# A change to a kernel

A Trainium2 kernel in raw Bass. Each change is traced through the code before it is run; then its result is given, and at the end why.

## The inputs

From the reference program:

~~~python
D_MODEL = 1024
BATCH = 1
SEQ = 256
DEPTH = 2
CHUNK = 64
BRANCH_W = 512
N_BRANCH = 3
EPS = 1e-6
SG_BLOCK = 128
SG_GROUPS = 4
SG_GROUP_W = BRANCH_W // SG_GROUPS
MLA_HEADS = 8
MLA_NOPE = 64
MLA_ROPE = 32
MLA_QK = MLA_NOPE + MLA_ROPE
MLA_V = 64
MLA_Q_RANK = 256
MLA_KV_RANK = 128
ROPE_THETA = 10000.0
Q_BLOCK = 128
GLA_HEADS = 4
GLA_DK = 64
GLA_DV = 128
GLA_GATE_RANK = 16
GLA_TAU = 16.0
SPLITS = (BRANCH_W, BRANCH_W, BRANCH_W,
          MLA_Q_RANK, MLA_KV_RANK, MLA_ROPE, MLA_HEADS * MLA_V,
          GLA_HEADS * GLA_DK, GLA_HEADS * GLA_DK, GLA_HEADS * GLA_DV,
          GLA_GATE_RANK, GLA_HEADS * GLA_DV,
          N_BRANCH * D_MODEL)
IN_COLS = sum(SPLITS)
DEPTH_2 = 1
HEAD_DIM = 64
GRID_W = 64
N_MEM = 256
NA_HEADS = 6
NA_WIN_ROWS = 8
NA_WIN_COLS = 16
ML_HEADS = 4
ML_CHUNK = 64
GDN_HEADS = 6
GDN_CHUNK = 64
CONV_K = 5
N_DIR = 2
XA_HEADS = 4
XA_HEAD_DIM = D_MODEL // XA_HEADS
D_FF = 4 * D_MODEL
NA_WIDTH = NA_HEADS * HEAD_DIM
def setup_inputs(seed=0):
    out = dict(first_inputs(seed))
    for name, value in second_inputs(seed + 1).items():
        if name != "x":
            out[name + "_2"] = value
    return out
def setup_inputs(seed=0):
    import zlib
    import numpy as np
    out = dict(_drawn_inputs(seed))
    spreads = {}
    factors = {'sg_ln_g': 8.0,
     'sg_ln_b': 8.0,
     'sg_b': 7.864,
     'mla_cq_g': 8.0,
     'mla_ckv_g': 8.0,
     'mla_q_g': 8.0,
     'mla_k_g': 8.0,
     'gla_o_g': 5.069,
     'norm_mix_w_2': 3.162,
     'na_rel_bias_2': 8.0,
     'ml_i_bias_2': 64.0,
     'ml_norm_w_2': 28.445,
     'gdn_norm_w_2': 8.0,
     'norm_xa_w_2': 8.0,
     'norm_mem_w_2': 8.0,
     'norm_ffn_w_2': 11.812,
     'norm_out_w_2': 8.13}
    for name, (base, spread) in spreads.items():
        noise = np.random.default_rng([zlib.crc32(name.encode()), seed]).standard_normal(out[name].shape)
        drawn = base * np.exp(spread * noise) if base else spread * noise
        out[name] = jnp.asarray(drawn.astype(out[name].dtype))
    for name, factor in factors.items():
        out[name] = (out[name] * factor).astype(out[name].dtype)
    return out
~~~

## The kernel

This version passes the check below. Parts that the changes do not touch are left out, as marked.

~~~python
from contextlib import ExitStack
import numpy as np
import concourse.bass as bass
from concourse import mybir
from concourse.alu_op_type import AluOpType as ALU
F32 = mybir.dt.float32
F32R = mybir.dt.float32r
I32 = mybir.dt.int32
I8 = mybir.dt.int8
ACT = mybir.ActivationFunctionType
X = mybir.AxisListType.X
P = 128
S = 256
T = S // P
D = 1024
KD = D // P
BANK = 512
EPS = 1e-6
# ... lines 19 to 24 left out
COL_U, COL_V, COL_Z = 0, 512, 1024
COL_CQ, COL_CKV, COL_KR, COL_ZB = 1536, 1792, 1920, 1952
COL_QC, COL_KC, COL_VC, COL_GC, COL_ZC, COL_GATE = 2464, 2720, 2976, 3488, 3504, 4016
# ... lines 28 to 32 left out
SLOTS1 = [(COL_CQ, 416, 1), (COL_U, 512, 1), (COL_V, 512, 1), (COL_Z, 512, 1), (COL_ZB, 512, 1),
# ... lines 34 to 43 left out
NH, HD, GW = 6, 64, 64
MLH = 4
# ... lines 46 to 57 left out
CHUNK_W = KD // CHUNKS * 528
RAW, RING_HI = 6, 4
# ... lines 60 to 62 left out
R_NORM, R_MIX, R_XA, R_MEM, R_FFN, R_CQ, R_CKV, R_SGB, R_CONV, R_END = 0, 16, 24, 32, 40, 48, 52, 54, 62, 107
# ... lines 64 to 67 left out
def build(nc, A, out):
    ctx = ExitStack()
    with ctx:
# ... lines 71 to 74 left out
        def ev(name):
            if name not in sems:
                sems[name] = ctx.enter_context(nc.semaphore(name))
            return sems[name]
# ... lines 79 to 88 left out
        xT = sb("xT", [P, KD, S])
        xn = sb("xn", [P, T * D])
        hT = sb("hT", [P, 2, KD, S], F32R)
        ring = sb("ring", [P, RAW, CHUNK_W])
        ring_lo = nc.alloc_sbuf_tensor_at("ring_lo", [P, RAW, CHUNK_W], F32R, offset=nc.sbuf_base - 4 * RAW * CHUNK_W)
        ring_hi = sb("ring_hi", [P, RING_HI, CHUNK_W], F32R)
        proj_all = sb("proj", [P, T * COL_GATE])
# ... lines 96 to 98 left out
        ident = sb("ident", [P, P])
# ... lines 100 to 103 left out
        cols = sb("cols", [P, R_END])
        rin = sb("rin", [P, 32])
        rout = sb("rout", [P, 32])
        rtmp = sb("rtmp", [P, 32])
        ssq = sb("ssq", [P, 32])
        posi = sb("posi", [P, T], I32)
# ... lines 110 to 121 left out
        psum = ctx.enter_context(nc.psum_tensor("psum", [P, 8, BANK], F32))
        def at(where, off, *shape):
            n = int(np.prod(shape))
            ap = where[:, off:off + n]
            if len(shape) == 1:
                return ap
            names = "abcde"[:len(shape)]
            return ap.rearrange("p (%s) -> p %s" % (" ".join(names), " ".join(names)),
                                **dict(zip(names[1:], shape[1:])))
        proj = at(proj_all, 0, T, COL_GATE)
        gate = at(arena, 0, 3 * KD, S)
        RA, RB, RC, PB = 6144, 9216, 13312, 17408
# ... lines 134 to 157 left out
        x_sq = at(arena, RC, KD, S)
        sq_sum = at(arena, RC + 2048, S)
        gate_b = sb("gate_b", [P, 3 * KD * DEPTH])
        rx = sb("rx", [P, T])
        rx_more = sb("rx_more", [P, T])
# ... lines 163 to 183 left out
        first = at(proj_all, 7760, 2, 64)
# ... lines 185 to 219 left out
        PC = 22656
        ml_w, gd_w = at(arena, PC, 256), at(arena, PC + 256, 384)
        if_b, dt_b, a_log = at(arena, PC + 640, 16), at(arena, PC + 656, 12), at(arena, PC + 668, 12)
# ... lines 223 to 250 left out
        out_g = at(arena, 18432, D)
# ... lines 252 to 254 left out
        final = at(proj_all, 0, T, 2, BANK)
# ... lines 256 to 262 left out
        def open_bank(pe, name, n=1):
            while turn[0] % 8 + n > 8 or held & set(range(turn[0] % 8, turn[0] % 8 + n)):
                turn[0] += 1
            b = turn[0] % 8
            turn[0] += n
            for lead, use in sorted({last[c] for c in range(b, b + n) if last[c]}):
                pe.wait_ge(bank_free[lead], use)
            uses[b] += 1
            for c in range(b, b + n):
                last[c] = (b, uses[b])
            assert name not in where, name
            where[name] = (b, uses[b])
            return bank_view(b, n)
        def bank_view(b, n):
            return psum[:, b, :] if n == 1 else psum[:, b:b + n, :].rearrange("p b n -> p (b n)")
        def filled(ins, name):
            ins.then_inc(bank_full[where[name][0]], 1)
        def full(eng, name, n=1):
            b, u = where[name]
            eng.wait_ge(bank_full[b], u)
            return bank_view(b, n)
        def copied(eng, *names):
            for b in sorted({where[n][0] for n in names}):
                eng.wait_ge(bank_free[b], max(where[n][1] for n in names if where[n][0] == b))
        def free(name):
            return bank_free[where[name][0]], where[name][1]
# ... lines 289 to 293 left out
        def w_cols(w, c0, n, more=False):
            rows_ = KD // CHUNKS
            for c in range(CHUNKS):
                src = w[c * rows_ * P:(c + 1) * rows_ * P, c0:c0 + n].rearrange("(k p) n -> p k n", p=P)
                if more:
                    i = len(chunks) - CHUNKS + c
                    parts, k, width = chunks[i]
# ... lines 301 to 306 left out
        def landed(c):
            return 16 * sum(len(chunks[i][0]) for i in range(c % RAW, c + 1, RAW))
        def chunk_view(where_, places, c):
            _, k, n = chunks[c]
            return where_[:, c % places, 0:k * n].rearrange("p (k n) -> p k n", n=n)
        def plain(view):
            return view.bitcast(F32)
# ... lines 314 to 322 left out
        for c0, n in SLOTS2:
            w_cols(A["w_in_2"][0], c0, n)
        for c0 in SLOTS2T:
            n = min(SLOT2T, C_GDQ - c0)
            w_cols(A["w_in_2"][0], c0, n)
# ... lines 328 to 343 left out
        @block.tensor
        def _(pe):
            mm = nc.tensor.matmul
# ... lines 347 to 360 stand in the diff
                made["chunk_used"] = made.get("chunk_used", 0) + 1
                release.append((ev("chunk_used"), made["chunk_used"]))
            def slot_done(name):
                release.append((bank_full[where[name][0]], where[name][1]))
            def split_mm(b, lhs, rhs, start, stop, **how):
                mm(b, lhs[0], rhs[0], start=start, stop=False, **how)
                mm(b, lhs[0], rhs[1], start=False, stop=False, **how)
                return mm(b, lhs[1], rhs[0], start=False, stop=stop, **how)
            def parts_of(x_, *where_):
                return [x_[(slice(None), z, *where_)] for z in range(2)]
            def squares_sum(i):
                def stage():
                    pe.wait_ge(ev("sq_sum_ready"), i + 1)
                    b = open_bank(pe, ("ms", i))
                    for t in range(T):
                        m = mm(b[:, t:t + 1], sq_sum[:, t * P:(t + 1) * P], ones[:, 0:1], start=True, stop=True)
                    filled(m, ("ms", i))
                return stage
            def rms_row(i):
                def stage():
                    pe.wait_ge(ev("rx_ready"), i + 1)
                    b = open_bank(pe, ("rx_row", i))
                    for t in range(T):
                        m = mm(b[:, t * P:(t + 1) * P], rx[:, t:t + 1].to_broadcast([P, P]), ident[:, :], start=True, stop=True)
                    filled(m, ("rx_row", i))
                return stage
            def hold(names):
                banks = [open_bank(pe, n) for n in names]
                held.update(where[n][0] for n in names)
                return banks
            def let_go(names):
                held.difference_update(where[n][0] for n in names)
            def run(steps, after={}):
# ... lines 394 to 405 stand in the diff
                            for j in range(KD // CHUNKS):
                                k = KD // CHUNKS * c + j
                                m = split_mm(b[:, 0:n], parts_of(lhs, k, slice(t * P, (t + 1) * P)),
                                            [z[:, j, q * n:(q + 1) * n] for z in w],
                                            start=(k == 0), stop=(k == KD - 1))
                            if c == CHUNKS - 1:
                                filled(m, (*tag, t, q))
                    if c < CHUNKS - 1:
                        chunk_used(m)
                    else:
# ... lines 416 to 423 stand in the diff
                    return split_mm(banks[2 * t + h], parts_of(lhs, k, slice(t * P, (t + 1) * P)),
                                    [z[:, 0, h * BANK:(h + 1) * BANK] for z in w], start=(k == 0), stop=(k == 4 * parts - 1))
                for part in range(parts - 1):
                    ready(part)
                    for k in range(4):
                        w = take_chunk()
# ... lines 430 to 432 left out
                        chunk_used(m)
                ready(parts - 1)
                k0 = 4 * (parts - 1)
                last_ones = []
                for t in range(T):
                    for h in range(2):
                        for k in range(4):
                            if len(last_ones) == k:
                                last_ones.append(take_chunk())
# ... lines 442 to 445 left out
            def rows_T_steps(tag, rhs, n, ready, pair=2):
                names = [(*tag, g) for g in range(4)]
                banks = hold(names)
# ... lines 449 to 473 left out
            def T_steps(tag, rhs, tiles=4):
                names = [(*tag, g) for g in range((tiles + 1) // 2)]
                banks = hold(names)
                for c in range(CHUNKS):
                    w = take_chunk()
                    for f in range(tiles):
                        b = banks[f // 2][:, (f % 2) * S:(f % 2 + 1) * S]
                        for j in range(KD // CHUNKS):
                            k = KD // CHUNKS * c + j
                            m = split_mm(b, [z[:, j, f * P:(f + 1) * P] for z in w], parts_of(rhs, k, slice(None)),
                                        start=(k == 0 and f % 2 == 0), stop=(k == KD - 1), skip_group_check=True)
                        if c == CHUNKS - 1 and (f % 2 or f == tiles - 1):
                            filled(m, (*tag, f // 2))
                    if c < CHUNKS - 1:
                        chunk_used(m)
# ... lines 489 to 491 left out
                    yield c
            def gemm_T(tag, rhs, tiles=4, after={}):
                run(T_steps(tag, rhs, tiles), after)
            pe.wait_ge(ev("ones_ready"), 1)
            for _ in range(7):
                mm(psum[:, 7, 0:P], ones[:, :], ones[:, :], start=True, stop=True)
            pe.wait_ge(ev("ident_ready"), 1)
# ... lines 499 to 525 stand in the diff
                    b = open_bank(pe, ("cT", l, t))
                    for k in range(3):
                        m = turn_(b[:, k * P:(k + 1) * P], cn[:, t, k * P:(k + 1) * P], ident[:, :])
                    filled(m, ("cT", l, t))
                p1(3)
# ... lines 531 to 542 left out
                p1(4)
                p1(5)
                p1(6)
# ... lines 546 to 584 left out
                for t in range(T):
                    b = pv[t]
                    for pr in range(MH // 2):
                        for k in range(t + 1):
                            for z in range(2):
                                h = 2 * pr + z
                                src = pT[:, 0, h, :] if t == 0 else pT[:, 1 + h // 4, 2 * (h % 4) + k, :]
# ... lines 592 to 671 left out
                def turn_branch(i):
# ... lines 673 to 676 left out
                    c0 = (COL_ZB, COL_U, COL_ZC)[i]
# ... lines 678 to 691 left out
                gemm_rows_T(("wo", l), hT, KD, lambda k: pe.wait_ge(ev("mlo_ready"), 4 * l + k // 2 + 1))
# ... lines 693 to 697 left out
            def chunk_pairs(tag, heads, n, lhs, rhs):
                banks = [open_bank(pe, (*tag, d)) for d in range(2)]
# ... lines 700 to 755 left out
            def scaled_key_turns():
                pe.wait_ge(ev("gdkb_ready"), 1)
                for t in range(T):
                    for d in range(2):
                        flat = gd_kb[:, t, d, :, :].rearrange("p h n -> p (h n)")
# ... lines 761 to 815 left out
            def crossed(tag, lhs, rhs, col):
                banks, done_ = [open_bank(pe, (*tag, z)) for z in range(2)], {}
# ... lines 818 to 846 left out
            def window_scores(t):
                pe.wait_ge(ev("bias_ready"), t + 1)
                banks = [open_bank(pe, ("nas", t, z), 2) for z in range(2)]
# ... lines 850 to 859 left out
            def window_turns(t):
                pe.wait_ge(ev("nap_ready"), 6 * (t + 1))
                for q in range(3):
                    flat = na_s[t][:, :, :, :].rearrange("p z r n -> p (z r n)")
# ... lines 864 to 868 left out
            banks, moved = [open_bank(pe, ("ao", t)) for t in range(T)], {}
# ... lines 870 to 1049 left out
            mixed = rows_T_steps(("wo2",), y2T, KD, lambda k: pe.wait_ge(ev("lo_made"), SPLITS1 * DEPTH + 2 * (1 + k // 3 if k < 5 else 3)))
# ... lines 1051 to 1091 left out
            gemm_rows(("f2",), h1T, 8, lambda part: pe.wait_ge(ev("h1_ready"), 2 * (part + 1)))
        @block.vector
        def _(dve):
            V = nc.vector
            def v(ins, name="dve"):
                done(dve, ins, name)
            def vf(ins, name="dve"):
                told(ins, name)
            def rsqrt(n):
                r, y, z = rin[:, 0:n], rout[:, 0:n], rtmp[:, 0:n]
                v(V.tensor_scalar(y.bitcast(I32), r.bitcast(I32), 1, None, ALU.arith_shift_right))
                v(V.tensor_scalar(y.bitcast(I32), y.bitcast(I32), -1.0, float(RSQRT_GUESS), ALU.mult, ALU.add))
                for _ in range(3):
                    v(V.tensor_tensor(z, y, y, ALU.mult))
                    v(V.scalar_tensor_tensor(out=z, in0=z, scalar=-0.5, in1=r, op0=ALU.mult, op1=ALU.mult))
                    v(V.scalar_tensor_tensor(out=y, in0=z, scalar=1.5, in1=y, op0=ALU.add, op1=ALU.mult))
            lo_next = [0]
            def weights_lo(n):
                for _ in range(n):
                    c = lo_next[0]
                    lo_next[0] += 1
                    dve.wait_ge(ev("whi_ready"), c + 1)
                    V.tensor_tensor(chunk_view(ring_lo, RAW, c), chunk_view(ring, RAW, c), plain(chunk_view(ring_hi, RING_HI, c)),
                                    ALU.subtract).then_inc(ev("wlo_ready"), 1)
            def residual_sum(i, tag, g):
                dst = xT[:, 2 * g:2 * g + 2, :].rearrange("p a b -> p (a b)")
                v(V.tensor_tensor(dst, dst, full(dve, (*tag, g)), ALU.add), free((*tag, g)))
            def residual_low(i, g, g0, dst_r=hT):
                for k in (2 * g, 2 * g + 1):
# ... lines 1121 to 1141 stand in the diff
                v(V.tensor_tensor(x_sq[:, 0:2, :], x_sq[:, 0:2, :], x_sq[:, 2:4, :], ALU.add))
                vf(V.tensor_tensor(sq_sum, x_sq[:, 0, :], x_sq[:, 1, :], ALU.add), "sq_sum_ready")
            def rms(i):
                b = full(dve, ("ms", i))
                v(V.tensor_scalar(rin[:, 0:2], b[:, 0:2], 1.0 / D, EPS, ALU.mult, ALU.add), free(("ms", i)))
                rsqrt(2)
                v(V.tensor_copy(rx[:, :], rout[:, 0:2]), "rx_ready")
# ... lines 1149 to 1151 left out
            def low(name, b, dst_lo, dst_hi, scale):
                hi_seen[0] += 1
                dve.wait_ge(ev("hi_made"), hi_seen[0])
                ins = V.scalar_tensor_tensor(out=dst_lo, in0=b, scalar=scale, in1=plain(dst_hi), op0=ALU.mult, op1=ALU.subtract)
# ... lines 1156 to 1158 left out
            def rotary_tables():
                dve.wait_ge(ev("pos_in"), 16)
                v(V.tensor_copy(posf[:, :], posi[:, :]))
# ... lines 1162 to 1172 left out
            for l in range(DEPTH):
                if l == 0:
                    vf(V.tensor_copy(cols[:, 0:R_MIX], full(dve, "norm_cols")[:, 0:R_MIX]), free("norm_cols"))
                if l:
                    weights_lo(2)
# ... lines 1178 to 1185 stand in the diff
                weights_lo(2)
                if l == 0:
                    b = full(dve, "cols")
                    vf(V.tensor_scalar(gate_b[:, :], b[:, P:P + 48], 0.5, None, ALU.mult))
                    vf(V.tensor_copy(cols[:, R_MIX:R_END], b[:, R_MIX:R_END]), free("cols"))
# ... lines 1191 to 1197 left out
                vf(V.tensor_scalar(rin[:, 0:2], ssq[:, 4:6], 1.0 / 256, EPS, ALU.mult, ALU.add))
                v(V.tensor_scalar(rin[:, 2:4], ssq[:, 6:8], 1.0 / 128, EPS, ALU.mult, ALU.add))
                rsqrt(4)
                for t in range(T):
                    vf(V.tensor_scalar(cn[:, t, 0:256], proj[:, t, COL_CQ:COL_CQ + 256], rout[:, t:t + 1], None, ALU.mult))
                for t in range(T):
                    ins = V.tensor_scalar(cn[:, t, 256:384], proj[:, t, COL_CKV:COL_CKV + 128], rout[:, 2 + t:3 + t], None,
# ... lines 1205 to 1345 left out
                for n in range(1, 3):
                    for pr in range(2):
                        c = 2 * (n - 1) + pr
                        c0 = (n % 2) * BANK + (n // 2) * 256 + pr * P
# ... lines 1350 to 1412 left out
                def branch_gated(i, q):
# ... lines 1414 to 1417 left out
                    dve.wait_ge(ev("gate_ready"), 3 * KD * l + c + 2)
# ... lines 1419 to 1518 left out
            def running_maxima():
# ... lines 1520 to 1522 left out
                for j in range(4):
                    for d in range(2):
                        n = j if d == 0 else 3 - j
                        src, dst = ml_row[0:MLH, 0, d, n * CH:(n + 1) * CH], ml_max[0:MLH, 0, d, n * CH:(n + 1) * CH]
                        if d:
                            src, dst = src[:, ::-1], dst[:, ::-1]
# ... lines 1529 to 1538 left out
                for q in range(2):
                    for d in range(2):
                        src = ml_m[0:MLH, d, q:q + 4]
                        if d:
                            src = src[:, ::-1]
# ... lines 1544 to 1912 left out
            residual_low(4, 0, R_FFN)
            residual_sum(4, ("wxo",), 2)
            residual_low(4, 1, R_FFN)
            residual_sum(4, ("wxo",), 3)
            residual_low(4, 2, R_FFN)
            lo_until(75)
            residual_low(4, 3, R_FFN)
# ... lines 1920 to 1923 left out
            vf(V.tensor_tensor(rx_more[:, :], rx[:, :], rx[:, :], ALU.mult))
            for i in range(16):
                weights_lo(2)
                if i == 6:
                    for t in range(T):
                        for h in range(2):
                            c = t * D + h * BANK
                            vf(V.tensor_copy(xn[:, c:c + BANK], full(dve, ("xt", t, h))), free(("xt", t, h)))
                dve.wait_ge(ev("h1hi_ready"), i + 1)
                vf(V.tensor_tensor(h1T[:, 1, 2 * i:2 * i + 2, :], h1[:, i % 4, :, :], plain(h1T[:, 0, 2 * i:2 * i + 2, :]),
# ... lines 1934 to 1958 stand in the diff
            def a(ins, name="act"):
                done(act, ins, name)
            def af(ins, name="act"):
                told(ins, name)
            def residual_hi(tag, g0, *gs, dst_r=hT):
                for g in gs:
# ... lines 1965 to 1973 stand in the diff
                    c = hi_next[0]
                    hi_next[0] += 1
                    act.wait_ge(ev(f"raw_full{c % RAW}"), landed(c))
# ... lines 1977 to 1982 stand in the diff
                    c = 2 * g + k
                    af(AC(hT[:, 0, c, :], b[:, k * S:(k + 1) * S], ACT.Copy, scale=cols[:, R_MEM + c:R_MEM + c + 1]), "memhi_ready")
            def high(name, dst, shape, scale=1.0):
                b = full(act, name).rearrange("p (a b) -> p a b", a=shape)
                af(AC(dst, b, ACT.Copy, scale=scale), "hi_made")
            def copy_out(name, dst, n, shape=None, scale=1.0, func=ACT.Copy, rows_=P, banks=1):
                b = full(act, name, banks)[0:rows_, 0:n]
                if shape:
                    b = b.rearrange("p (a b) -> p a b", a=shape)
                af(AC(dst, b, func, scale=scale), free(name))
            act.dma_start(rows[R_NORM:R_MIX, :], A["norm_g"].rearrange("l (k p) -> (l k) p", p=P)).then_inc(ev("norm_in"), 16)
            for l in range(DEPTH):
                def p1(i):
                    c0, n, parts = SLOTS1[i]
                    n //= parts
                    for t in range(T):
                        for q in range(parts):
                            copy_out(("p1", l, i, t, q), proj[:, t, c0 + q * n:c0 + (q + 1) * n], n, scale=rx[:, t:t + 1])
                def gates(i):
                    for g in range(2):
                        copied(act, ("gate", l, i, g))
                        for c in (4 * i + 2 * g, 4 * i + 2 * g + 1):
                            o = 3 * KD * l + c
                            af(AC(gate[:, c, :], gate[:, c, :], ACT.Tanh, scale=0.5, bias=gate_b[:, o:o + 1]), "gate_ready")
                if l:
                    weights_hi(2)
# ... lines 2009 to 2024 stand in the diff
                for t in range(T):
                    a(AC(tmp[:, 0:256], proj[:, t, COL_CQ:COL_CQ + 256], ACT.Square, accum_out=ssq[:, 4 + t:5 + t]))
                for t in range(T):
                    a(AC(tmp[:, 0:128], proj[:, t, COL_CKV:COL_CKV + 128], ACT.Square, accum_out=ssq[:, 6 + t:7 + t]),
                      "cssq_ready" if t else "act")
                weights_hi(1)
                p1(1)
                weights_hi(4)
                p1(2)
                copied(act, *[("p1", l, i, t, 0) for i in (1, 2) for t in range(T)])
                a(AC(at(tmp, 0, T, 1024), proj[:, :, 0:1024], ACT.Square), "uvsq_ready")
                if l == 0:
                    act.wait_ge(ev("angle_ready"), 1)
                    af(AC(trig[:, 1, :, 0:HALF], ang, ACT.Sin, scale=-1.0))
# ... lines 2039 to 2043 left out
                af(AC(tmp[:, 0:2048], tmp[:, 0:2048], ACT.Tanh, scale=GELU_C), "uvtanh_ready")
# ... lines 2045 to 2090 left out
                flat = xn[:, 1536:2048]
# ... lines 2092 to 2160 left out
            def hi_until(c):
                weights_hi(mix + c - hi_next[0])
# ... lines 2163 to 2171 left out
            hi_until(6)
            a(AC(mem_sq, mem[:, 0, :], ACT.Square, accum_out=ssq[:, 26:27]), "ssq_ready")
            af(AC(mem_sq, mem[:, 1, :], ACT.Square, accum_out=ssq[:, 27:28]), "ssq_ready")
            hi_until(12)
            conv_centre(0)
            conv_centre(1)
            hi_until(15)
            conv_centre(2)
            hi_until(16)
            conv_centre(3)
            hi_until(17)
            conv_tanh(0)
            hi_until(19)
# ... lines 2185 to 2187 left out
            act.wait_ge(ev("second_in"), 16 * N_SECOND_DMA)
            af(AC(at(arena, PC, 640), at(arena, PC, 640), ACT.Copy, scale=0.5), "w_ready")
            p2(0)
            copied(act, *[("p2", 0, t, q) for t in range(T) for q in range(2)])
# ... lines 2192 to 2201 stand in the diff
            copy_out(("gT", 1, 0), gd[:, 1, 0:384], 384)
            hi_until(22)
            p2(1)
            copy_out(("gT", 0, 1), gd[:, 0, 384:768], 384)
            copy_out(("gT", 1, 1), gd[:, 1, 384:768], 384)
            copied(act, *[("gT", t, q) for t in range(T) for q in range(2)])
            af(AC(at(arena, 1536, T, 12 * HD), gd[:, :, 0:768], ACT.Square), "gdsq_ready")
            conv_tanh(2)
            hi_until(23)
            copy_out("cum", cum, 80)
            hi_until(26)
            copy_out(("gT", 0, 2), gd[:, 0, 768:1152], 384)
            copy_out(("gT", 1, 2), gd[:, 1, 768:1152], 384)
            af(AC(ot, proj2[:, :, C_MLO:C_MLO + 256], ACT.Tanh, scale=0.5), "ot_ready")
            act.wait_ge(ev("gdarg_ready"), 1)
            e1 = gd_e[:, :, :, :].rearrange("p q t n -> p (q t n)")
            af(AC(e1, e1, ACT.Exp), "gde_ready")
            hi_until(27)
# ... lines 2220 to 2267 left out
            def window_exp(t, z):
# ... lines 2269 to 2274 left out
                AC(rtmp[:, 31:32], na_sum[:, 0:1], ACT.Copy).then_inc(free(("nas", t, z))[0], 1)
# ... lines 2276 to 2379 left out
            hi_until(74)
            residual_hi(("wxo",), R_FFN, 0)
            residual_hi(("wxo",), R_FFN, 1)
            residual_hi(("wxo",), R_FFN, 2)
            hi_until(75)
            residual_hi(("wxo",), R_FFN, 3)
            hi_until(76)
            squares()
            for i in range(8):
                weights_hi()
                for g in range(2):
# ... lines 2391 to 2393 left out
                    n = ("f1", i, g)
                    b = full(act, n).rearrange("p (a b) -> p a b", a=2)
                    a(AC(h1[:, k % 4, :, :], b, ACT.Relu), free(n))
                    a(AC(h1[:, k % 4, :, :], h1[:, k % 4, :, :], ACT.Square))
# ... lines 2398 to 2419 stand in the diff
                              pattern=[[-1, P]], channel_multiplier=1), "ident_ready")
# ... lines 2421 to 2426 stand in the diff
                    g(G.memset(blk[r:r + CH, r:r + CH], 1.0))
                g(G.affine_select(out=causal[:, 0, :], in_=blk[:, :], compare_op=ALU.is_ge, fill=0.0, base=0,
                                  pattern=[[1, P]], channel_multiplier=-1))
# ... lines 2430 to 2449 left out
            def layer_vectors(l):
                if l:
                    pool.wait_ge(ev("y2_ready"), l)
                for dst, src in ((sgw, A["sg_w"][l].rearrange("g i j -> i g j")),
# ... lines 2454 to 2462 left out
                    pool.dma_start(dst, src).then_inc(ev("layer_in"), 16)
            def second_vectors():
                pool.wait_ge(ev("y2_ready"), DEPTH)
                for dst, src in ((ml_w, across(A["ml_norm_w_2"][0], 256)), (gd_w, across(A["gdn_norm_w_2"][0], 384)),
                                 (if_b[:, 0:8], across(A["ml_i_bias_2"][0], 8)), (if_b[:, 8:16], across(A["ml_f_bias_2"][0], 8)),
                                 (dt_b, across(A["gdn_dt_bias_2"][0], 12)), (a_log, across(A["gdn_a_log_2"][0], 12))):
                    pool.dma_start(dst, src).then_inc(ev("second_in"), 16)
            def relative_bias(first, last):
                bias = A["na_rel_bias_2"]
                rows_n, cols_n = bias.shape[2], bias.shape[3]
                for n in range(first, last):
                    t, rl, h = n // (2 * NH), n // NH % 2, n % NH
                    pool.wait_ge(ev("wlo_ready"), lo_at["second"] + 2 + 3 * n // 2)
                    off = h * rows_n * cols_n + (7 - 2 * t - rl) * cols_n + 15 - 63
                    src = bass.AP(tensor=bias.tensor, offset=bias.offset + off, ap=[[1, 64], [cols_n, 4], [1, GW]])
                    dst = na_raw[64 * rl:64 * rl + 64, t, h, :].rearrange("p (a b) -> p a b", a=4)
                    pool.dma_start(dst, src).then_inc(ev(f"bias_in{t}"), 16)
# ... lines 2480 to 2505 left out
            for r in (0, CH):
                q = slice(r, r + CH)
                g(G.tensor_copy(own_eye[q, :], ident[q, q]))
                for d in range(2):
                    g(G.tensor_copy(own[q, d, :], causal[q, d, q]))
                    g(G.tensor_tensor(nstrict[q, d, :], ident[q, q], causal[q, d, q], ALU.subtract))
            g(G.memset(first[:, :, :], 0.0))
            for r in range(2):
                g(G.memset(first[64 * r:64 * r + 1, r, :], 1.0), "second_const" if r else "pool")
            relative_bias(13, 24)
            pool.wait_ge(ev("mixed_ready"), 1)
# ... lines 2517 to 2525 stand in the diff
                                    (R_MEM, A["norm_mem_w_2"].rearrange("l (k p) -> (l k) p", p=P)),
                                    (R_FFN, A["norm_ffn_w_2"].rearrange("l (k p) -> (l k) p", p=P)),
                                    (R_CQ, A["mla_cq_g"].rearrange("l (k p) -> (l k) p", p=P)),
                                    (R_CKV, A["mla_ckv_g"]),
                                    (R_SGB, A["sg_b"].rearrange("l g p -> (l g) p")),
                                    (R_CONV, A["gdn_conv_w_2"][0].rearrange("k (j p) -> (k j) p", p=P))):
                        sp_.dma_start(rows[r0:r0 + row_src.shape[0], :], row_src).then_inc(ev("rows_in"), 16)
                    for l in range(DEPTH):
                        sp_.dma_start(gate_rows[3 * KD * l:3 * KD * (l + 1), :],
                                      A["b_gate"][l].rearrange("(a n) -> a n", n=P)).then_inc(ev("rows_in"), 16)
                if c >= RAW:
                    sp_.wait_ge(*release[c - RAW])
                for w0, w, src in parts:
                    sp_.dma_start(chunk_view(ring, RAW, c)[:, :, w0:w0 + w], src).then_inc(ev(f"raw_full{c % RAW}"), 16)
            for t in range(T):
                sp_.wait_ge(ev("out_ready"), t + 1)
                sp_.dma_start(out[0, t * P:(t + 1) * P, t * BANK:(t + 1) * BANK], final[:, t, t, :]).then_inc(ev("stored"), 16)
            sp_.wait_ge(ev("stored"), 16 * 2 * T)
_INS = ['x', 'positions', 'norm_g', 'w_in', 'b_gate', 'sg_ln_g', 'sg_ln_b', 'sg_w', 'sg_b', 'mla_cq_g', 'mla_ckv_g',
# ... lines 2545 to 2563 left out
~~~

## The check

Each version is built for the chip and then run in the instruction-level simulator with its race detector on. The run must end, and the outputs must be finite and agree with the reference within bounds. A version can fail by a data race, a semaphore race, a deadlock, NaN or inf, wrong values, a read of memory that it has not written, or a refusal by the build. The simulator fills memory that was never written with NaN and refuses most reads of bytes that still belong to an earlier tile.

## Change 1, to the kernel above

~~~diff
--- before.py
+++ after.py
@@ -347,14 +347,17 @@
             turn_ = nc.tensor.transpose
             used = [0]
             x_parts = [0, 0]
-            def take_chunk():
+            def take_chunk(half=False):
                 c = used[0]
                 used[0] += 1
                 if x_parts[1]:
                     x_parts[0] += 2
                     x_parts[1] -= 1
-                    pe.wait_ge(ev("xlo_ready"), x_parts[0])
-                pe.wait_ge(ev("wlo_ready"), c + 1)
+                    pe.wait_ge(ev("xlo_ready"), x_parts[0] - half)
+                if half:
+                    pe.wait_ge(ev("wlo_half"), 1)
+                else:
+                    pe.wait_ge(ev("wlo_ready"), c + 1)
                 return chunk_view(ring_hi, RING_HI, c), chunk_view(ring_lo, RAW, c)
             def chunk_used(m):
                 m.then_inc(ev("chunk_used"), 1)
@@ -394,12 +397,23 @@
                 for c, _ in enumerate(steps):
                     if c in after:
                         after[c]()
-            def cols_steps(tag, lhs, parts=1):
+            def cols_steps(tag, lhs, parts=1, first=False):
                 names = [(*tag, t, q) for t in range(T) for q in range(parts)]
                 banks = dict(zip(names, hold(names)))
                 for c in range(CHUNKS):
-                    w = take_chunk()
+                    w = take_chunk(first and c == 0)
                     n = w[0].shape[2] // parts
+                    if first and c == 0:
+                        for j in range(2):
+                            if j:
+                                pe.wait_ge(ev("xlo_ready"), x_parts[0])
+                                pe.wait_ge(ev("wlo_ready"), 1)
+                            for t in range(T):
+                                m = split_mm(banks[(*tag, t, 0)][:, 0:n], parts_of(lhs, j, slice(t * P, (t + 1) * P)),
+                                            [z[:, j, :] for z in w], start=(j == 0), stop=False)
+                        chunk_used(m)
+                        yield c
+                        continue
                     for t in range(T):
                         for q in range(parts):
                             b = banks[(*tag, t, q)]
@@ -416,8 +430,8 @@
                         slot_done((*tag, T - 1, parts - 1))
                         let_go(names)
                     yield c
-            def gemm_cols(tag, lhs, parts=1, after={}):
-                run(cols_steps(tag, lhs, parts), after)
+            def gemm_cols(tag, lhs, parts=1, after={}, first=False):
+                run(cols_steps(tag, lhs, parts, first), after)
             def gemm_rows(tag, lhs, parts, ready):
                 banks = [open_bank(pe, (*tag, t, h)) for t in range(T) for h in range(2)]
                 def product(k, w, t, h):
@@ -499,27 +513,29 @@
             pe.wait_ge(ev("norm_in"), 16)
             b = open_bank(pe, "norm_cols")
             filled(turn_(b[:, 0:R_MIX], rows[0:R_MIX, :], ident[0:R_MIX, 0:R_MIX]), "norm_cols")
-            pe.wait_ge(ev("x_in"), 16 * T)
-            for g in range(4):
-                b = open_bank(pe, ("x0", g))
-                for k in range(2):
-                    for t in range(T):
-                        c = t * D + (2 * g + k) * P
-                        m = turn_(b[:, k * S + t * P:k * S + (t + 1) * P], xn[:, c:c + P], ident[:, :])
-                filled(m, ("x0", g))
+            def input_turns(half):
+                pe.wait_ge(ev(f"x_in{half}"), 16)
+                for g in (2 * half, 2 * half + 1):
+                    b = open_bank(pe, ("x0", g))
+                    for k in range(2):
+                        for t in range(T):
+                            c = t * D + (2 * g + k) * P
+                            m = turn_(b[:, k * S + t * P:k * S + (t + 1) * P], xn[:, c:c + P], ident[:, :])
+                    filled(m, ("x0", g))
+            input_turns(0)
             for l in range(DEPTH):
                 def p1(i, after={}):
-                    gemm_cols(("p1", l, i), hT, parts=SLOTS1[i][2], after=after)
+                    gemm_cols(("p1", l, i), hT, parts=SLOTS1[i][2], after=after, first=(l == 0 and i == 0))
                 def gates(i):
                     gemm_T(("gate", l, i), hT)
                 x_parts[:] = [KD * l, CHUNKS]
-                p1(0)
+                p1(0, {} if l else {0: lambda: input_turns(1)})
                 if l == 0:
                     pe.wait_ge(ev("rows_in"), 16 * N_ROWS_DMA)
                     b = open_bank(pe, "cols")
                     turn_(b[:, 0:R_END], rows[0:R_END, :], ident[0:R_END, 0:R_END])
                     filled(turn_(b[:, P:P + 48], gate_rows[0:48, :], ident[0:48, 0:48]), "cols")
-                p1(1, {0: squares_sum(l)})
+                p1(1, {0 if l else 1: squares_sum(l)})
                 p1(2, {0: rms_row(l)})
                 pe.wait_ge(ev("cn_ready"), l + 1)
                 for t in range(T):
@@ -1121,21 +1137,29 @@
                     dve.wait_ge(ev("xhi_ready"), KD * i + k + 1)
                     vf(V.scalar_tensor_tensor(out=dst_r[:, 1, k, :], in0=xT[:, k, :], scalar=cols[:, g0 + k:g0 + k + 1],
                                              in1=plain(dst_r[:, 0, k, :]), op0=ALU.mult, op1=ALU.subtract), "xlo_ready")
-            def residual(i, tag, g0, between=(0, 0, 0, 0, 0), dst_r=hT):
+            def residual(i, tag, g0):
                 for g in range(5):
                     if g < 4:
-                        dst = xT[:, 2 * g:2 * g + 2, :].rearrange("p a b -> p (a b)")
-                        b = full(dve, (*tag, g))
-                        if i:
-                            v(V.tensor_tensor(dst, dst, b, ALU.add), free((*tag, g)))
-                        else:
-                            v(V.tensor_copy(dst, b), free((*tag, g)))
+                        residual_sum(i, tag, g)
                     if g:
-                        for k in (2 * g - 2, 2 * g - 1):
-                            dve.wait_ge(ev("xhi_ready"), KD * i + k + 1)
-                            vf(V.scalar_tensor_tensor(out=dst_r[:, 1, k, :], in0=xT[:, k, :], scalar=cols[:, g0 + k:g0 + k + 1],
-                                                     in1=plain(dst_r[:, 0, k, :]), op0=ALU.mult, op1=ALU.subtract), "xlo_ready")
-                    weights_lo(between[g])
+                        residual_low(i, g - 1, g0)
+            def input_low(g):
+                b = full(dve, ("x0", g))
+                dve.wait_ge(ev("xhi_ready"), 2 * g + 2)
+                for k in (2 * g, 2 * g + 1):
+                    vf(V.scalar_tensor_tensor(out=hT[:, 1, k, :], in0=b[:, k % 2 * S:(k % 2 + 1) * S],
+                                             scalar=cols[:, R_NORM + k:R_NORM + k + 1], in1=plain(hT[:, 0, k, :]),
+                                             op0=ALU.mult, op1=ALU.subtract), "xlo_ready")
+            def input_kept(g):
+                dst = xT[:, 2 * g:2 * g + 2, :].rearrange("p a b -> p (a b)")
+                dve.wait_ge(ev("sq_ready"), g + 1)
+                vf(V.tensor_copy(dst, full(dve, ("x0", g))), free(("x0", g)))
+            def first_weights_lo():
+                lo_next[0] += 1
+                for j, (seen, name) in enumerate((("whi_half", "wlo_half"), ("whi_ready", "wlo_ready"))):
+                    dve.wait_ge(ev(seen), 1)
+                    V.tensor_tensor(chunk_view(ring_lo, RAW, 0)[:, j, :], chunk_view(ring, RAW, 0)[:, j, :],
+                                    plain(chunk_view(ring_hi, RING_HI, 0)[:, j, :]), ALU.subtract).then_inc(ev(name), 1)
             def squares_added(i):
                 dve.wait_ge(ev("sq_ready"), 4 * (i + 1))
                 v(V.tensor_tensor(x_sq[:, 0:4, :], x_sq[:, 0:4, :], x_sq[:, 4:8, :], ALU.add))
@@ -1178,8 +1202,20 @@
                     residual(l, ("wo", l - 1), R_NORM + KD * l)
                     weights_lo(2)
                 else:
-                    residual(l, ("x0",), R_NORM, (0, 1, 1, 0, 2))
-                weights_lo(2)
+                    input_low(0)
+                    first_weights_lo()
+                    input_low(1)
+                    weights_lo(1)
+                    input_low(2)
+                    weights_lo(1)
+                    input_low(3)
+                    weights_lo(1)
+                    weights_lo(1)
+                    for g in range(4):
+                        input_kept(g)
+                    weights_lo(1)
+                if l:
+                    weights_lo(2)
                 squares_added(l)
                 weights_lo(2)
                 rms(l)
@@ -1934,25 +1970,37 @@
                                   ALU.subtract), "h1_ready")
             weights_lo(len(chunks) - lo_next[0])
             dve.wait_ge(ev("tail_in"), 16)
-            for t in range(T):
-                for h in range(2):
-                    dst = xn[:, t * D + h * BANK:t * D + (h + 1) * BANK]
-                    v(V.scalar_tensor_tensor(out=dst, in0=full(dve, ("f2", t, h)), scalar=rx_more[:, t:t + 1], in1=dst,
-                                             op0=ALU.mult, op1=ALU.add), free(("f2", t, h)))
-                    if t == 0:
-                        vf(V.tensor_tensor(final[:, t, h, :], dst, out_g[:, h * BANK:(h + 1) * BANK], ALU.mult))
-                if t:
-                    vf(V.tensor_tensor(final[:, t, 0, :], xn[:, t * D:t * D + BANK], out_g[:, 0:BANK], ALU.mult))
-                dve.wait_ge(ev("final_ssq"), 2 * (t + 1))
-                v(V.tensor_tensor(rin[:, 0:1], ssq[:, 2 * t:2 * t + 1], ssq[:, 2 * t + 1:2 * t + 2], ALU.add))
-                v(V.tensor_scalar(rin[:, 0:1], rin[:, 0:1], 1.0 / D, EPS, ALU.mult, ALU.add))
-                rsqrt(1)
-                v(V.tensor_copy(rx[:, t:t + 1], rout[:, 0:1]), "final_rms")
-                if t:
-                    v(V.scalar_tensor_tensor(out=final[:, t, 1, :], in0=xn[:, t * D + BANK:(t + 1) * D], scalar=rx[:, t:t + 1],
-                                             in1=out_g[:, BANK:D], op0=ALU.mult, op1=ALU.mult), "out_ready")
+            def out_piece(t, c0, n):
+                dst = xn[:, t * D + c0:t * D + c0 + n]
+                b = full(dve, ("f2", t, c0 // BANK))[:, c0 % BANK:c0 % BANK + n]
+                v(V.scalar_tensor_tensor(out=dst, in0=b, scalar=rx_more[:, t:t + 1], in1=dst, op0=ALU.mult, op1=ALU.add), "out_sum")
+                flat = final[:, t, :, :].rearrange("p h n -> p (h n)")
+                vf(V.tensor_tensor(flat[:, c0:c0 + n], dst, out_g[:, c0:c0 + n], ALU.mult))
+            def out_square(i, before):
+                dve.wait_ge(ev("final_ssq"), i + 1)
+                if before is None:
+                    v(V.tensor_scalar(rin[:, i:i + 1], ssq[:, i:i + 1], 1.0 / D, EPS, ALU.mult, ALU.add))
                 else:
-                    vf(V.tensor_scalar(final[:, t, 0, :], final[:, t, 0, :], rx[:, t:t + 1], None, ALU.mult), "out_ready")
+                    v(V.scalar_tensor_tensor(out=rin[:, i:i + 1], in0=ssq[:, i:i + 1], scalar=1.0 / D, in1=rin[:, before:before + 1],
+                                             op0=ALU.mult, op1=ALU.add))
+            def out_root(t, i):
+                r, y, z = rin[:, i:i + 1], rout[:, t:t + 1], rtmp[:, t:t + 1]
+                v(V.reciprocal(z, r), "final_inverse")
+                dve.wait_ge(ev("final_root"), t + 1)
+                v(V.tensor_tensor(z, y, y, ALU.mult))
+                v(V.scalar_tensor_tensor(out=z, in0=z, scalar=-0.5, in1=r, op0=ALU.mult, op1=ALU.mult))
+                v(V.scalar_tensor_tensor(out=rx[:, t:t + 1], in0=z, scalar=1.5, in1=y, op0=ALU.add, op1=ALU.mult), "final_rms")
+                vf(V.tensor_scalar(final[:, t, t, :], final[:, t, t, :], rx[:, t:t + 1], None, ALU.mult), "out_ready")
+            out_piece(0, 0, BANK)
+            out_piece(0, BANK, BANK)
+            out_square(0, None)
+            out_square(1, 0)
+            out_root(0, 1)
+            out_piece(1, 0, BANK)
+            out_square(2, None)
+            out_piece(1, BANK, BANK)
+            out_square(3, 2)
+            out_root(1, 3)
         @block.scalar
         def _(act):
             AC = nc.scalar.activation
@@ -1965,9 +2013,10 @@
                     copied(act, (*tag, g))
                     for k in (2 * g, 2 * g + 1):
                         af(AC(dst_r[:, 0, k, :], xT[:, k, :], ACT.Copy, scale=cols[:, g0 + k:g0 + k + 1]), "xhi_ready")
-            def squares():
+            def squares(i=1):
                 for g in range(4):
-                    af(AC(x_sq[:, 2 * g:2 * g + 2, :], xT[:, 2 * g:2 * g + 2, :], ACT.Square), "sq_ready")
+                    src = xT[:, 2 * g:2 * g + 2, :] if i else full(act, ("x0", g)).rearrange("p (a b) -> p a b", a=2)
+                    af(AC(x_sq[:, 2 * g:2 * g + 2, :], src, ACT.Square), "sq_ready")
             hi_next = [0]
             def weights_hi(n=CHUNKS):
                 for _ in range(n):
@@ -1977,6 +2026,16 @@
                     if c >= RING_HI:
                         act.wait_ge(*release[c - RING_HI])
                     AC(chunk_view(ring_hi, RING_HI, c), chunk_view(ring, RAW, c), ACT.Copy).then_inc(ev("whi_ready"), 1)
+            def input_hi(g):
+                b = full(act, ("x0", g))
+                for k in (2 * g, 2 * g + 1):
+                    af(AC(hT[:, 0, k, :], b[:, k % 2 * S:(k % 2 + 1) * S], ACT.Copy, scale=cols[:, R_NORM + k:R_NORM + k + 1]),
+                       "xhi_ready")
+            def first_weights_hi():
+                hi_next[0] += 1
+                act.wait_ge(ev("raw_full0"), landed(0))
+                for j, name in enumerate(("whi_half", "whi_ready")):
+                    AC(chunk_view(ring_hi, RING_HI, 0)[:, j, :], chunk_view(ring, RAW, 0)[:, j, :], ACT.Copy).then_inc(ev(name), 1)
             def memory_high(g):
                 b = full(act, ("memT", g))
                 for k in range(2):
@@ -2009,16 +2068,17 @@
                     residual_hi(("wo", l - 1), R_NORM + KD * l, 0, 1, 2, 3)
                     weights_hi(2)
                 else:
-                    residual_hi(("x0",), R_NORM, 0)
+                    copied(act, "norm_cols")
+                    input_hi(0)
+                    first_weights_hi()
+                    input_hi(1)
                     weights_hi(1)
-                    residual_hi(("x0",), R_NORM, 1)
+                    input_hi(2)
                     weights_hi(1)
-                    residual_hi(("x0",), R_NORM, 2)
-                    weights_hi(1)
-                    residual_hi(("x0",), R_NORM, 3)
-                    weights_hi(1)
-                squares()
-                weights_hi(6)
+                    input_hi(3)
+                    weights_hi(2)
+                squares(l)
+                weights_hi(6 if l else 5)
                 act.wait_ge(ev("rx_ready"), l + 1)
                 p1(0)
                 copied(act, ("p1", l, 0, 0, 0), ("p1", l, 0, 1, 0))
@@ -2192,10 +2252,10 @@
             af(AC(beta, proj2[:, :, K_GDB:K_GDB + 12], ACT.Tanh, scale=0.5))
             af(AC(zt, proj2[:, :, K_GDZ:K_GDZ + 384], ACT.Tanh, scale=0.5), "zt_ready")
             conv_tanh(1)
+            af(AC(a_log, a_log, ACT.Exp))
+            hi_until(20)
             act.wait_ge(ev("sp_ready"), 1)
-            af(AC(a_log, a_log, ACT.Exp))
             a(AC(spl, sp, ACT.Abs))
-            hi_until(20)
             a(AC(spl, spl, ACT.Exp, scale=-1.0))
             af(AC(spl, spl, ACT.Ln, bias=1.0), "spln_ready")
             copy_out(("gT", 0, 0), gd[:, 0, 0:384], 384)
@@ -2398,22 +2458,28 @@
                     af(AC(h1T[:, 0, 2 * k:2 * k + 2, :], h1[:, k % 4, :, :], ACT.Copy), "h1hi_ready")
             for _ in range(7):
                 weights_hi()
-            for t in range(T):
-                for h in range(2):
-                    c = t * D + h * BANK
-                    copied(act, ("f2", t, h))
-                    a(AC(at(proj_all, 2048, BANK), xn[:, c:c + BANK], ACT.Square, accum_out=ssq[:, 2 * t + h:2 * t + h + 1]), "final_ssq")
+            a(AC(rtmp[:, 2:3], rx[:, 0:1], ACT.Sqrt))
+            def out_sums(i, t, c0, n):
+                act.wait_ge(ev("out_sum"), i + 1)
+                a(AC(at(proj_all, 2048, n), xn[:, t * D + c0:t * D + c0 + n], ACT.Square, accum_out=ssq[:, i:i + 1]), "final_ssq")
+            def out_root(t):
+                act.wait_ge(ev("final_inverse"), t + 1)
+                a(AC(rout[:, t:t + 1], rtmp[:, t:t + 1], ACT.Sqrt), "final_root")
                 act.wait_ge(ev("final_rms"), t + 1)
                 h = 1 - t
                 a(AC(final[:, t, h, :], final[:, t, h, :], ACT.Copy, scale=rx[:, t:t + 1]), "half_ready")
                 act.dma_start(out[0, t * P:(t + 1) * P, h * BANK:(h + 1) * BANK], final[:, t, h, :]).then_inc(ev("stored"), 16)
+            out_sums(0, 0, 0, BANK)
+            out_sums(1, 0, BANK, BANK)
+            out_root(0)
+            out_sums(2, 1, 0, BANK)
+            out_sums(3, 1, BANK, BANK)
+            out_root(1)
         @block.gpsimd
         def _(pool):
             G = nc.gpsimd
             def g(ins, name="pool"):
                 done(pool, ins, name)
-            pool.dma_start(posi[:, :], A["positions"].rearrange("a (t p) -> p (a t)", p=P),
-                           allow_slow_non_contiguous=True).then_inc(ev("pos_in"), 16)
             g(G.memset(ones[:, :], 1.0), "ones_ready")
             g(G.memset(ident[:, :], 0.0))
             g(G.affine_select(out=ident[:, :], in_=ident[:, :], compare_op=ALU.not_equal, fill=1.0, base=0,
@@ -2421,6 +2487,8 @@
             for i in range(HALF):
                 f = np.float32(1.0) / np.power(np.float32(THETA), np.float32(i) * np.float32(2.0) / np.float32(ROPE))
                 g(G.memset(freq[:, i:i + 1], float(np.float32(f))), "const_ready" if i == HALF - 1 else "pool")
+            pool.dma_start(posi[:, :], A["positions"].rearrange("a (t p) -> p (a t)", p=P),
+                           allow_slow_non_contiguous=True).then_inc(ev("pos_in"), 16)
             def masks():
                 g(G.memset(blk[:, :], 0.0))
                 for r in (0, CH):
@@ -2517,9 +2585,13 @@
             pool.dma_start(out_g, across(A["norm_out_w_2"], D)).then_inc(ev("tail_in"), 16)
         @block.sync
         def _(sp_):
-            for t in range(T):
-                sp_.dma_start(xn[:, t * D:(t + 1) * D], A["x"][0, t * P:(t + 1) * P, :]).then_inc(ev("x_in"), 16)
+            def input_half(half):
+                sp_.dma_start(at(xn, 0, T, D)[:, :, half * BANK:(half + 1) * BANK],
+                              A["x"][0].rearrange("(t p) d -> p t d", p=P)[:, :, half * BANK:(half + 1) * BANK]).then_inc(ev(f"x_in{half}"), 16)
+            input_half(0)
             for c, (parts, _, _) in enumerate(chunks):
+                if c == 1:
+                    input_half(1)
                 if c == RAW:
                     for r0, row_src in ((R_MIX, A["norm_mix_w_2"].rearrange("l (k p) -> (l k) p", p=P)),
                                     (R_XA, A["norm_xa_w_2"].rearrange("l (k p) -> (l k) p", p=P)),
~~~

### Trace

1. Hunks in order.
 - `take_chunk(half)`: waits `xlo_ready` one lower and `wlo_half` instead of `wlo_ready`.
 - `cols_steps(first)`: chunk 0 is split by row block j.
 - `input_turns`: banks `("x0", g)`, semaphores `x_in0` and `x_in1`; `squares_sum(0)` moves to step 1.
 - DVE `input_low`, `input_kept`, `first_weights_lo`: read x0 from PSUM, write `hT` low, `xT` and `ring_lo`.
 - DVE tail: `out_piece`, `out_square`, `out_root` on `xn`, `final`, `rin`, `rout`, `rtmp`, `rx`.
 - ACT: `squares(i)`, `input_hi`, `first_weights_hi`, the layer-0 order, `a_log` Exp and `hi_until(20)` moved, a tail with Sqrt.
 - Pool: the `posi` DMA is later. SP: `xn` is loaded in column halves.

2. Input halves. `at(xn, 0, T, D)[:, :, half * BANK:...]` covers columns 0–511 or 512–1023 of both t. Groups 0 and 1 read `(2 * g + k) * P`, at most 384 plus 128, so half 0 holds them; groups 2 and 3 lie in half 1. Each half has its own semaphore reaching 16. SP issues half 1 at `c == 1` with no wait before it. These reads are covered.

3. Banks for layer 0. `norm_cols` takes 0, x0 groups 0 and 1 take 1 and 2, `p1(0)` holds 3 and 4, then groups 2 and 3 take 5 and 6, and `cols` takes 7. `p1(1)` takes 0 and 1, and `ms` takes 2. Bank 0 waits for the `norm_cols` copy, bank 1 for `input_kept(0)`, bank 2 for `input_kept(1)`. The warm-up in bank 7 is written by PE only. The two open `p1(0)` groups share no bank with the transposes between them.

4. Chunk 0 on PE. `x_parts` becomes 2; with half the waits are `xlo_ready` 1 and `wlo_half` 1, so j=0 has its `hT` and weight block. Before j=1 come `xlo_ready` 2 and `wlo_ready` 1. Then `chunk_used(m)` once, `yield c`, `continue`. Start is set only for j=0, and chunk 1 resumes at k=2 with start false. Chunks 1 to 3 wait for `xlo_ready` 4, 6, 8. One release per chunk is kept, so `release` still indexes by c.

5. Chunk 0's weights. `ring_lo` sits on the bytes of `ring`. Could DVE overwrite raw data that ACT still reads? DVE writes block j=0 after `whi_half` 1, while ACT reads block j=1, other bytes; DVE's j=1 waits for `whi_ready` 1. The later `whi_ready` and `wlo_ready` counts still equal c+1. `landed(0)` is awaited first on ACT.

6. `cols` before use. The DVE copy of `norm_cols` uses `vf`, so DVE does not wait for it itself. ACT's `copied(act, "norm_cols")` does, and `input_low(0)` waits for `xhi_ready` 2, which ACT gives after that. Both uses of the scale are ordered.

7. Deadlock over chunks.
 - ACT makes chunks 0 to 4, squares, then 5 to 9; 4+6 before is 5+5 now. Chunk 4 needs `release[0]`, given by PE after the two `input_low(0)` parts and the chunk 0 lows.
 - DVE makes lows 0 to 4, keeps x0, then makes low 5: six in all, as before (4+2).
 - `p1(1)` needs `input_kept(0)`, which needs `sq_ready` 1 after ACT's chunk 4; that closes.
 - `squares_sum(0)` comes after PE's chunk 5. DVE reaches `squares_added` right after low 5, then lows 6 and 7, then `rms` waits for `ms`. ACT's chunk 8 needs PE's chunk 4, and chunk 9 needs chunk 5. Then `rx_ready` lets ACT copy `p1(0)`, which `p1(2)` needs for banks 3 and 4. No cycle appears.

8. PSUM readers. `input_low(g)` reads its bank after ACT's two `input_hi` reads (`xhi_ready` 2g+2), and `input_kept(g)` reads after `sq_ready` g+1, so the bank is freed only after the squares. Is `squares(0)` for g=3 ordered against `input_low(3)`? ACT's chunk 4 waits only for `chunk_used` 1, which implies `input_low(0)`, not 1 to 3. So ACT and DVE may read banks 2, 5 and 6 together. No data hazard results, as both only read. The Trainium skill, on the PSUM page, states that ScalarE and VectorE reads of one bank and quadrant at once collide on silicon. This is a real exposure on the chip; whether the simulator's detector counts two reads is not printed.

9. `xT` after `input_kept`. Its `vf` raises only `bank_free`, and DVE touches `xT` again in layer 1's `residual_sum`. PE waits for each of those frees when it reopens the bank, and its later `wo` fill is awaited by DVE, so the writes have landed. In layer 1 `squares(1)` reads `xT` as before. `xhi_ready` and `xlo_ready` end layer 0 at 8, so `KD * i + k + 1` still fits.

10. `a_log` Exp. Its bytes come from the `second_in` DMAs, awaited earlier on ACT. `hi_until(20)` is now ahead of the `sp_ready` wait; it used to precede `spln_ready`, and only ACT's `a_log` Exp and Abs lay between the `sp_ready` wait and it; the Abs's `spl` goes to ACT's next instructions. The DVE lines that make `sp` are left out; earlier high parts can only help them.

11. Tail, sums. DVE `v(..., "out_sum")` makes counts 1 to 4; ACT's `out_sums(i)` waits i+1 and raises `final_ssq` to i+1, which `out_square(i)` awaits. `rin[0]` holds the first half plus EPS, `rin[1]` adds the second; likewise 2 and 3. ACT's scratch at 2048 lies past `final`, which ends at 2048. Each `out_piece` product is followed by a `v` on "dve" in `out_square` before any reader, so `final` is ordered for DVE and, through `final_rms`, for ACT.

12. Tail, root. `rtmp` gets 1/r, ACT's Sqrt writes `rout[:, t]`, and one Newton step gives rx: z = -0.5·y²·r, then (z+1.5)·y, correct. ACT waits `final_inverse` t+1, DVE `final_root` t+1, with no circular wait. The warm-up Sqrt reads `rx`, made before the last chunks ACT waited on, and writes `rtmp[:, 2:3]`, apart from columns 0 and 1. The `a` form completes it before `final_ssq`, hence before DVE rewrites `rx`. Stores: ACT sends half 1-t, SP half t; four stores, 64 in all.

13. Operands. `input_low` and `out_piece` have one PSUM tensor and one SBUF tensor, which the Trainium skill's PSUM page allows. The `posi` DMA is still awaited through `pos_in`.

14. Weighing. No data hazard, count error or cycle was found. The riskiest new access is the shared reading of x0 banks by `squares(0)` and `input_low`; it holds no write, and the later free is closed by `dve.wait_ge(ev("sq_ready"), g + 1)`. The likeliest failure would be a bank conflict there; a pass is expected.

Verdict before the run: it passes the check (chance of passing: 72 in 100).

### Result

The version failed with a data race.

~~~text
PsumBankConflict: PSUM bank conflict (core 0): Activation READ(psum) and the earlier DVE READ(psum) both use PSUM bank 2, partitions 0-31, and nothing orders them: the earlier instruction is DVE instruction #7 and engine Activation is only synchronized with DVE instructions through #5.
Prior Instruction I-8822 : DVE TensorScalarPtr out=[dt.float32r@hT_set+2816:[[4096, 128], [1, 256]]] in=[dt.float32@psum_set+1280:[[4096, 128], [1, 256]], dt.float32@cols_set+3:[[107, 128], [1, 1]], dt.float32@hT_set+768:[[4096, 128], [1, 256]]] op0=AluOpType.mult reverse0=False op1=AluOpType.subtract reverse1=False apply_transpose=False is_tensor_scalar_addr=False is_scalar_tensor_tensor=True is_tensor_tensor_scan=False negate_second_output=False  update:S[xlo_ready]++1
Current Instruction I-11276 : ACT Activation wait:S[bank_full2]>=1 out=[dt.float32@arena_set+13824:[[23488, 128], [1, 512]]] in=[dt.float32@psum_set+1024:[[4096, 128], [1, 512]], 0, 1, 0] func=ActivationFunctionType.Square  update:S[sq_ready]++1
~~~

## Trying a fix

Step 8 found this: ACT's `squares(0)` read of bank 2 is unordered with DVE #7, the k=3 product of `input_low(1)`; ACT's `release[0]` wait reaches only #5, chunk 0's second low part. `squares` must wait for `xlo_ready` 2g+2, also covering banks 5 and 6.

~~~diff
--- before.py
+++ after.py
@@ -2016,4 +2016,6 @@
             def squares(i=1):
                 for g in range(4):
+                    if not i:
+                        act.wait_ge(ev("xlo_ready"), 2 * g + 2)
                     src = xT[:, 2 * g:2 * g + 2, :] if i else full(act, ("x0", g)).rearrange("p (a b) -> p a b", a=2)
                     af(AC(x_sq[:, 2 * g:2 * g + 2, :], src, ACT.Square), "sq_ready")
~~~

Count 2g+2 is raised by the last `input_low(g)` read, so each square follows both DVE reads of its bank, and `input_kept(g)` still follows the square. DVE reaches count 8 needing only `whi_ready` 3 and `xhi_ready` 8, both raised by ACT before `squares(0)`, so no cycle forms. Layer 1 keeps its path. What remains is a fault later in the run, such as the rewritten tail, that this stop hid. Chance of passing: 85 in 100.

The patched version passed the check.

The run confirms that the one added wait closes the bank conflict and that no further fault was hidden in this check; the patched version was not run on a chip. It cures the fault: the square of group g follows both DVE reads of its bank. It gives up the overlap of those two reads in groups 1 to 3. For group 0 the wait adds nothing, since `release[0]` already implies `input_low(0)`.

## Why change 1 failed

The rule comes from the message and the Trainium skill's PSUM page alike: two different engines on one bank and quadrant need an order between them, reads against reads included. `full` orders a reader only after the bank's fill. Before the change, ACT's `squares()` read `xT` in SBUF, and for the x0 banks DVE was the reader, so no such pair existed.

On a chip, accesses that overlap raise `PSUM_COLLISION` and mostly give wrong reads; whether these two would overlap in time is not shown by a run.

The trace in hindsight. Step 8 found the exact pair and the missing order, "So ACT and DVE may read banks 2, 5 and 6 together", then set it aside with "No data hazard results, as both only read", although it cited the page saying that such reads collide and called the pair a real exposure on the chip. What it left open, whether the detector counts two reads, the result answered: it does. Step 14 still named a bank conflict there as the likeliest failure, but weighed against it that the reading holds no write and that `dve.wait_ge(ev("sq_ready"), g + 1)` closes the later free. That wait orders `input_kept` after the squares; it does not order `input_low` before them.

The printed code showed this: `input_low` waits for `xhi_ready` and so follows ACT's `input_hi`, while nothing in `squares(0)` waited for `xlo_ready`. Step 14's forecast of a pass falls with this. The bank numbering in step 3 holds.

To carry over. When a change makes a second engine read a PSUM bank directly, check that its read is ordered, before and after, against every read and write that another engine makes in the same bank and quadrant: a wait on the bank's fill does not order two readers, and two reads conflict too.
